# A change to a kernel

A Trainium2 kernel in raw Bass. Each change is traced through the code before it is run; then its result is given, and at the end why.

## The inputs

From the reference program:

~~~python
D_MODEL = 1024
BATCH = 1
SEQ = 512
DEPTH = 1
N_MEM = 256
HEAD_DIM = 64
A_HEADS = 8
A_WIDTH = A_HEADS * HEAD_DIM
IDX_HEADS = 4
IDX_DIM = 64
TOPK_MAX = 256
B_HEADS = 4
B_VDIM = 2 * HEAD_DIM
B_WIDTH = B_HEADS * B_VDIM
MIX_WIDTH = A_WIDTH + B_WIDTH
IN_SIZES = (A_WIDTH, HEAD_DIM, HEAD_DIM, IDX_HEADS * IDX_DIM, IDX_DIM, IDX_HEADS,
            2 * B_HEADS * HEAD_DIM, 2 * B_HEADS * HEAD_DIM, B_WIDTH)
IN_COLS = sum(IN_SIZES)
X_HEADS = 4
X_HEAD_DIM = D_MODEL // X_HEADS
D_FF = 2816
CONV_W = 3
ROPE_THETA = 10000.0
EPS = 1e-6
Q_BLOCK = 128
HG_HEADS = 8
HG_DIM = 128
HG_WIDTH = HG_HEADS * HG_DIM
HG_CHUNK = 32
MLA_HEADS = 8
QK_NOPE = 128
QK_ROPE = 64
QK_DIM = QK_NOPE + QK_ROPE
V_DIM = 128
Q_LORA = 3 * D_MODEL // 8
KV_LORA = D_MODEL // 4
MLA_WIDTH = MLA_HEADS * V_DIM
N_BRANCH = 2
IN_SPLITS = (HG_WIDTH, HG_WIDTH, HG_WIDTH, HG_WIDTH,
             Q_LORA, KV_LORA, QK_ROPE, MLA_WIDTH,
             N_BRANCH * D_MODEL)
IN_COLS_2 = sum(IN_SPLITS)
def setup_inputs(seed=0):
    out = dict(first_inputs(seed))
    for name, value in second_inputs(seed + 1).items():
        if name != "x":
            out[name + "_2"] = value
    return out
def setup_inputs(seed=0):
    import zlib
    import numpy as np
    out = dict(_drawn_inputs(seed))
    spreads = {}
    factors = {'g_qa': 8.0,
     'g_ka': 8.0,
     'g_qb': 4.534,
     'g_kb': 4.815,
     'lam_q1': 6.18,
     'lam_k1': 8.0,
     'g_xattn': 8.0,
     'g_mem': 8.0,
     'g_xq': 8.0,
     'g_xk': 8.0,
     'g_ffn': 3.823,
     'conv_b': 5.629,
     'norm_g_2': 7.658,
     'b_gate_2': 8.0,
     'lb_logits_2': 8.0,
     'hg_norm_g_2': 29.887,
     'q_a_g_2': 8.0,
     'kv_a_g_2': 8.0,
     'final_norm_g_2': 7.716,
     'lam_k2': 2.925}
    for name, (base, spread) in spreads.items():
        noise = np.random.default_rng([zlib.crc32(name.encode()), seed]).standard_normal(out[name].shape)
        drawn = base * np.exp(spread * noise) if base else spread * noise
        out[name] = __import__('jax').numpy.asarray(drawn.astype(out[name].dtype))
    for name, factor in factors.items():
        out[name] = (out[name] * factor).astype(out[name].dtype)
    return out
~~~

## The kernel

This version passes the check below. Parts that the changes do not touch are left out, as marked.

~~~python
import math
from contextlib import ExitStack
import concourse.bass as bass
from concourse import mybir
F32 = mybir.dt.float32
F32R = mybir.dt.float32r
I32 = mybir.dt.int32
ALU = mybir.AluOpType
ACT = mybir.ActivationFunctionType
AX = mybir.AxisListType
P = 128
D = 1024
DC = D // P
SEQ = 512
TB = SEQ // P
N_MEM = 256
MB = N_MEM // P
BANKS = 8
BANK = 512
EPS = 1e-6
# ... lines 21 to 24 left out
X_HEADS, X_HEAD = 4, 256
D_FF = 2816
FC = D_FF // P
CONV_W = 3
LAMBDA_INIT = 0.8 - 0.6 * math.exp(-0.3 * 0)
HG_HEADS, HG_CHUNK = 8, 32
MLA_HEADS, NOPE, PE_DIM, V_DIM = 8, 128, 64, 128
Q_LORA, KV_LORA = 384, 256
# ... lines 33 to 38 left out
class Weights:
    RAW, SPLIT, SIZE = 2, 3, 2048
    def __init__(self, nc, ctx):
        sb = lambda name, n, dt: ctx.enter_context(nc.sbuf_tensor(name, [P, n, self.SIZE], dt))
# ... lines 43 to 45 left out
        sem = lambda name: ctx.enter_context(nc.semaphore(name))
# ... lines 47 to 50 left out
        self.tiles = []
# ... lines 52 to 57 left out
        before = self.need[-self.RAW] if len(self.tiles) >= self.RAW else 0
        self.tiles.append((chunks, cols, pieces))
        self.need.append(before + 16 * len(pieces))
    def plan_rows(self, w, k_chunks, col_tiles, per=4):
# ... lines 62 to 68 left out
    def view(self, ring, i, slots):
        kn, n, _ = self.tiles[i]
        return ring[:, i % slots, 0:kn * n].rearrange("p (k n) -> p k n", k=kn)
    def load_upto(self, sp, last):
        while self.n_loaded <= min(last, self.last()):
# ... lines 74 to 77 left out
            for k, c0, n, src in self.tiles[i][2]:
                dst = raw[:, :, :] if k is None else raw[:, k, c0:c0 + n]
                if k is not None and len(src.shape) == 3:
                    dst = dst.rearrange("p (h c) -> p h c", h=src.shape[1])
                sp.dma_start(dst, src).then_inc(self.loaded[i % self.RAW], 16)
            self.n_loaded += 1
    def round_upto(self, act, last):
        while self.n_rounded <= min(last, self.last()):
            i = self.n_rounded
            act.wait_ge(self.loaded[i % self.RAW], self.need[i])
            if i >= self.SPLIT:
                act.wait_ge(*self.used_at[i - self.SPLIT])
            act.activation(self.view(self.hi, i, self.SPLIT), self.view(self.raw, i, self.RAW),
                           ACT.Copy).then_inc(self.rounded, 1)
            self.n_rounded += 1
    def split_upto(self, pool, last):
        while self.n_split <= min(last, self.last()):
            i = self.n_split
            pool.wait_ge(self.rounded, i + 1)
            pool.tensor_tensor(self.view(self.lo, i, self.SPLIT), self.view(self.raw, i, self.RAW),
                               self.view(self.hi, i, self.SPLIT).bitcast(F32),
                               ALU.subtract).then_inc(self.split, 1)
            self.n_split += 1
# ... lines 101 to 106 left out
    def release(self, ins, sem=None, value=None):
        if sem is None:
            self.n_used += 1
            ins.then_inc(self.used, 1)
            sem, value = self.used, self.n_used
        self.used_at.append((sem, value))
class Core:
    def __init__(self, nc, ctx):
        self.nc = nc
        self.w = Weights(nc, ctx)
        self.bank = [ctx.enter_context(nc.psum_tensor(f"bank{i}", [P, BANK], F32))
                     for i in range(BANKS)]
        sem = lambda name: ctx.enter_context(nc.semaphore(name))
        self.ready = sem("product_ready")
        self.freed = sem("product_read")
# ... lines 122 to 126 left out
    def sem(self, name):
        self.n_sems += 1
        s = self.nc.alloc_semaphore(name=f"{name}_{self.n_sems}")
        self.sems.append(s)
        return s
# ... lines 132 to 135 left out
    def bank_of(self, g):
        return self.bank[self.first_bank + g % (BANKS - self.first_bank)]
# ... lines 138 to 141 left out
    def products_by_rows(self, pe, g, *args, **kw):
        for g in self.product_steps(pe, g, *args, **kw):
            pass
        return g
    def product_steps(self, pe, g, k_chunks, col_tiles, rows=TB, per=4, x0=0, columns=None):
# ... lines 147 to 176 left out
    def copy_steps(self, act, g, k_chunks, jobs, rows=TB, per=4):
# ... lines 178 to 180 left out
        for target, tiles in jobs:
            at = 0
# ... lines 183 to 197 left out
    def copy_group(self, act, g, dst, n):
        self.wait_group(act, g)
        act.activation(dst, self.bank_of(g)[:, 0:n], ACT.Copy).then_inc(self.freed, 1)
    def products_by_columns(self, pe, g, k_chunks, cols, x0=0, columns=None):
        hi, lo = self.w.take(pe, k_chunks, cols)
        for c in range(cols // P):
            self.wait_bank(pe, g)
            for k in range(k_chunks):
                if columns is not None and c == 0:
                    pe.wait_ge(columns.remainder, k + 1)
# ... lines 208 to 216 left out
    def stage(self, ctx, first_bank=0):
        self.first_bank = first_bank
        self.groups_at_start = self.groups
        self.tile0 = self.w.n_taken
        return ctx.enter_context(self.nc.Block())
    def ahead(self, n_tiles):
        return self.tile0 + n_tiles - 1 + self.w.SPLIT - 1
    def stream(self, block, n_tiles, moves=()):
        last = self.ahead(n_tiles)
        moved = self.sem("moved") if moves else None
        @block.sync
        def _(sp):
            for dst, src in moves:
                sp.dma_start(dst, src).then_inc(moved, 16)
            self.w.load_upto(sp, last + self.w.RAW)
            if moves:
                sp.wait_ge(moved, 16 * len(moves))
        @block.gpsimd
        def _(pool):
            self.w.split_upto(pool, last)
    def wait_group(self, eng, g):
        eng.wait_ge(self.ready, self.groups_at_start + g + 1)
def paced(steps, rounds):
    for _ in steps:
        for _round in range(rounds):
            yield
def together(*generators):
    running = list(generators)
    while running:
        running = [g for g in running if next(g, running) is not running]
        yield
class Turn:
    def __init__(self, eng, sem):
        self.eng, self.sem, self.n = eng, sem, 0
# ... lines 251 to 257 left out
def transfer(core, block, moves):
    if not moves:
        return
    moved = core.sem("moved")
    @block.sync
    def _(sp):
        for dst, src in moves:
            sp.dma_start(dst, src).then_inc(moved, 16)
# ... lines 266 to 277 stand in the diff
        if norm is not None:
# ... lines 279 to 300 stand in the diff
        act.wait_ge(self.mean, 1)
        act.activation(self.rms, self.ss, ACT.Sqrt).then_inc(self.rooted, 1)
    def scalar(self, act):
        if self.norm is not None:
            self.scalar_norm(act)
        self.scalar_round(act)
    def scalar_round(self, act):
        for c in range(self.chunks):
            act.wait_ge(self.turned, c + 1)
            act.activation(self.core.xh[:, self.x0 + c, 0:self.rows * P],
                           self.bank(c)[:, 0:self.rows * P], ACT.Copy,
                           scale=1.0 if self.gain is None else self.gain[:, c:c + 1])\
               .then_inc(self.rounded, 1)
    def vector_norm(self, dve):
        dve.wait_ge(self.squared, self.rows)
        dve.tensor_scalar(self.ss, self.ss, 1.0 / self.width, EPS, ALU.mult, ALU.add)\
           .then_inc(self.mean, 1)
        dve.wait_ge(self.rooted, 1)
        dve.reciprocal(self.rstd, self.rms).then_inc(self.mean, 1)
        dve.wait_ge(self.mean, 2)
        for tb in range(self.rows):
            dve.tensor_scalar(self.y[:, tb, 0:self.width], self.src[:, tb, :],
                              self.rstd[:, tb:tb + 1], None, ALU.mult).then_inc(self.scaled, 1)
    def vector(self, dve):
        if self.norm is not None:
            self.vector_norm(dve)
        self.vector_split(dve)
    def vector_split(self, dve):
        for c in range(self.chunks):
            dve.wait_ge(self.rounded, c + 1)
            hi = self.core.xh[:, self.x0 + c, 0:self.rows * P].bitcast(F32)
            lo = self.core.xl[:, self.x0 + c, 0:self.rows * P]
            bank = self.bank(c)[:, 0:self.rows * P]
            if self.gain is None:
                dve.tensor_tensor(lo, bank, hi, ALU.subtract).then_inc(self.remainder, 1)
            else:
                dve.scalar_tensor_tensor(lo, bank, self.gain[:, c:c + 1], hi,
                                         ALU.mult, ALU.subtract).then_inc(self.remainder, 1)
def to_columns(core, *args, **kw):
    with ExitStack() as ctx:
        block = core.stage(ctx)
        columns = Columns(core, *args, **kw)
        @block.tensor
        def _(pe):
            columns.tensor(pe)
        @block.scalar
        def _(act):
            columns.scalar(act)
        @block.vector
        def _(dve):
            columns.vector(dve)
class RowNorm:
    def __init__(self, core, x, y, small, gain=None):
        self.core, self.x, self.y, self.gain = core, x, y, gain
        self.added, self.at_start = core.freed, core.groups_at_start
        self.ss, self.mean, self.rms, self.rstd = (
            small[:, 0:8], small[:, 8:12], small[:, 12:16], small[:, 16:20])
        self.warm = small[:, 20:21]
        self.squared, self.halfway, self.meaned, self.rooted, self.inverse, self.scaled = (
            core.sem(n) for n in ("squared", "halfway", "mean", "rooted", "inverse", "scaled"))
    def scalar(self, act, half):
        for tb in range(TB):
# ... lines 363 to 365 left out
            act.activation(self.y[:, tb, cols], self.x[:, tb, cols], ACT.Square,
                           accum_out=self.ss[:, g:g + 1]).then_inc(self.squared, 1)
# ... lines 368 to 385 left out
    def vector_scale(self, dve, tb):
        dve.wait_ge(self.rooted, tb + 1)
        rstd = self.rstd[:, tb:tb + 1]
# ... lines 389 to 396 left out
def add_groups(core, dve, target, norm=None):
    for g in range(2 * TB):
        half, tb = divmod(g, TB)
# ... lines 400 to 410 left out
def turn_heads(core, moves, gains=None, transfers=()):
    with ExitStack() as ctx:
        turned, by_act, by_dve = (core.sem(n) for n in ("turned", "copied_act", "copied_dve"))
        block = core.stage(ctx)
        transfer(core, block, transfers)
        @block.tensor
        def _(pe):
            for g, (src, blocks, _) in enumerate(moves):
                if g >= BANKS:
                    pe.wait_ge((by_act, by_dve)[g % 2], (g - BANKS) // 2 + 1)
                for tb in range(blocks):
                    ins = pe.transpose(core.bank[g % BANKS][:, tb * P:(tb + 1) * P], src(tb),
                                       core.ident[:, :])
                ins.then_inc(turned, 1)
        @block.scalar
        def _(act):
            for g in range(0, len(moves), 2):
                act.wait_ge(turned, g + 1)
                act.activation(moves[g][2], core.bank[g % BANKS][:, 0:moves[g][1] * P], ACT.Copy,
                               scale=1.0 if gains is None or gains[g] is None else gains[g]).then_inc(by_act, 1)
        @block.vector
        def _(dve):
            for g in range(1, len(moves), 2):
                dve.wait_ge(turned, g + 1)
                dve.tensor_scalar(moves[g][2], core.bank[g % BANKS][:, 0:moves[g][1] * P],
                                  1.0 if gains is None or gains[g] is None else gains[g], None, ALU.mult)\
                   .then_inc(by_dve, 1)
def attention(core, units, scale, buf, beside=None, transfers=()):
    probs, turned_sb, small = buf
# ... lines 440 to 446 left out
    with ExitStack() as ctx:
# ... lines 448 to 451 left out
        block = core.stage(ctx, first_bank=0 if beside is None else 6)
        more = beside or {}
        if "tiles" not in more:
            transfer(core, block, transfers)
        @block.tensor
        def _(pe):
            other = more["tensor"](pe) if "tensor" in more else iter(())
            for i in range(n + 3):
# ... lines 460 to 479 left out
                if 0 <= j < n:
                    _, keys, _, values, width, _ = units[j]
# ... lines 482 to 492 left out
        if "tiles" in more:
            core.stream(block, more["tiles"], moves=transfers)
        @block.vector
        def _(dve):
            turn = Turn(dve, finish_step)
            other = more["vector"](dve) if "vector" in more else iter(())
            for i in range(n + 3):
                if i < n:
# ... lines 501 to 504 left out
                    dve.tensor_tensor_reduce(
                        out=probs[:, i % P_SLOTS, 0:keys], in0=S[i % S_RING][:, 0:keys], in1=bias,
                        scale=scale(i) if callable(scale) else scale, scalar=-3.0e38,
# ... lines 508 to 523 left out
        def _(act):
            other = more["scalar"](act) if "scalar" in more else iter(())
            for i in range(n + 3):
                j = i - 2
                if 0 <= j < n:
# ... lines 529 to 532 left out
                    act.activation(turned_sb[:, j % T_SLOTS, 0:keys], T[j % T_RING][:, 0:keys],
                                   ACT.Copy).then_inc(turned_copied, 1)
                if i < n:
# ... lines 536 to 538 left out
                    act.activation(p, p, ACT.Exp, bias=peak[:, i:i + 1],
                                   accum_out=sums[:, i:i + 1]).then_inc(weights_ready, 1)
# ... lines 541 to 543 left out
def add_product(core, source, target, norm=None, final=None):
    with ExitStack() as ctx:
        block = core.stage(ctx)
        columns = Columns(core, *source[0], **source[1])
        rows_norm = RowNorm(core, target, *norm, gain=final and final[0]) if norm else None
        @block.tensor
        def _(pe):
            columns.tensor(pe)
            core.products_by_rows(pe, 0, DC, HALVES, columns=columns)
        if final is None:
            core.stream(block, 4)
        else:
            gain, gain_source, out, out_stored = final
            gain_in = core.sem("gain_in")
            @block.sync
            def _(sp):
                sp.dma_start(gain, gain_source).then_inc(gain_in, 16)
                core.w.load_upto(sp, core.ahead(4) + core.w.RAW)
                for tb in range(TB):
                    sp.wait_ge(rows_norm.scaled, tb + 1)
                    sp.dma_start(out[:, tb, :], rows_norm.y[:, tb, :]).then_inc(out_stored, 16)
                sp.wait_ge(out_stored, 16 * TB)
            @block.gpsimd
            def _(pool):
                core.w.split_upto(pool, core.ahead(4))
        @block.scalar
        def _(act):
            columns.scalar(act)
            core.w.round_upto(act, core.tile0 + 3)
            if rows_norm is not None:
                rows_norm.scalar(act, 0)
            core.w.round_upto(act, core.ahead(4))
            if rows_norm is not None:
                rows_norm.scalar(act, 1)
        @block.vector
        def _(dve):
            columns.vector(dve)
# ... lines 581 to 586 stand in the diff
    x1, x2 = v[:, :, :, 0:HALF], v[:, :, :, HALF:HEAD]
    wide = lambda a: a.unsqueeze(2).to_broadcast([P, rows, heads, HALF])
    t1 = t1[:, 0:rows * heads * HALF].rearrange("p (t h d) -> p t h d", t=rows, h=heads)
    t2 = t2[:, 0:rows * heads * HALF].rearrange("p (t h d) -> p t h d", t=rows, h=heads)
    turn.wait()
    turn(dve.tensor_tensor(t1, x2, wide(sb), ALU.mult))
    turn(dve.tensor_tensor(t2, x1, wide(sa), ALU.mult))
    turn(dve.tensor_tensor(x1, x1, wide(ca), ALU.mult))
# ... lines 595 to 598 left out
    done(dve.tensor_tensor(x2, x2, t2, ALU.add))
    done.wait()
def plan_weights(w, t):
    w.plan_rows(t["w_in"], DC, IN_TILES)
    for name in ("w_xk", "w_xv", "w_out", "w_xq", "w_xo"):
        w.plan_rows(t[name], DC, HALVES)
    for c in range(FC // 2):
        for c0 in (c * 2 * P, D_FF + c * 2 * P):
            w.plan_rows(t["w_ffn_in"], DC, ((c0, 2 * P),), per=DC)
    for k0 in range(0, FC, 4):
        w.plan_rows(t["w_ffn_out"][k0 * P:min(FC, k0 + 4) * P, :], min(4, FC - k0), HALVES)
    w.plan_rows(t["w_in_2"], DC, [(c, 2 * P) for c in range(HQ, HI, 2 * P)], per=DC)
    w.plan_rows(t["w_in_2"], DC, ((HI, 512), (HI + 512, 512)))
    w.plan_rows(t["w_in_2"], DC, ((HZ, 512), (HZ + 512, 512)))
# ... lines 613 to 626 left out
def two_blocks(nc, t, out, x_saved, y_saved, columns_saved, stop=None):
    ctx = ExitStack()
    with ctx:
        sb = lambda name, shape, dt=F32: ctx.enter_context(nc.sbuf_tensor(name, shape, dt))
        core = Core(nc, ctx)
# ... lines 632 to 635 left out
        columns = sb("column_vectors", [P, 160])
        trig = sb("trig", [P, 2, 2 * TB * HALF])
        small = sb("small", [P, 160])
# ... lines 639 to 642 left out
        out_stored = ctx.enter_context(nc.semaphore("out_stored"))
        def view(at, *dims):
            n = 1
            for d in dims:
                n *= d
            a = arena[:, at:at + n]
            if len(dims) == 2:
                return a.rearrange("p (a b) -> p a b", a=dims[0])
            return a
        g_mix, g_xattn, g_mem, g_ffn, g_second = (columns[:, 8 * i:8 * i + 8] for i in range(5))
        conv_w, conv_b = columns[:, 40:106], columns[:, 106:128]
        q_a_gain, kv_a_gain, lb_logits = columns[:, 128:131], columns[:, 131:133], columns[:, 133:149]
# ... lines 655 to 670 left out
        with ExitStack() as c:
# ... lines 672 to 677 left out
            def _(sp):
                core.w.load_upto(sp, 1)
                sp.wait_ge(made, 1)
                at = 0
# ... lines 682 to 689 left out
                at = 0
# ... lines 691 to 737 left out
            def _(pe):
                pe.wait_ge(made, 5)
                pe.wait_ge(loaded, 16 * N_LOADS)
                pe.transpose(core.bank[0][:, 0:P], rows_v[:, 0, :], ident[:, :])
                pe.transpose(core.bank[0][:, P:2 * P], rows_v[:, 1, :], ident[:, :]).then_inc(turned, 1)
# ... lines 743 to 823 left out
        with ExitStack() as c:
            squared, meaned, rooted, step = (core.sem(s) for s in ("squared", "mean", "rooted", "step"))
            rotated, twice, turned, copied, mem_in = (core.sem(s) for s in (
# ... lines 827 to 851 left out
            def _(sp):
                core.w.load_upto(sp, core.tile0 + 9)
                sp.wait_ge(meaned, 7)
                sp.dma_start(mem, t["mem"].rearrange("l (t p) d -> p (l t) d", p=P)).then_inc(mem_in, 16)
                core.w.load_upto(sp, core.ahead(10) + core.w.RAW)
                sp.wait_ge(mem_in, 16)
            @block.gpsimd
            def _(pool):
                core.w.split_upto(pool, core.ahead(10))
            @block.scalar
            def _(act):
                columns.scalar(act)
                for j, target in enumerate(targets):
# ... lines 865 to 876 left out
                    for i in {1: (0,), 2: (1,), 3: (2, 3)}.get(j, ()):
                        n, at = TB * normed_heads[i][1], i % 2 * 32
# ... lines 879 to 887 left out
            def _(dve):
# ... lines 889 to 891 left out
                def finish(j):
                    src, heads = normed_heads[j]
                    n, at = TB * heads, j % 2 * 32
# ... lines 895 to 910 left out
                for j in range(4):
                    src, heads = normed_heads[j]
                    mean = small[:, j % 2 * 32:j % 2 * 32 + TB * heads]
# ... lines 914 to 925 left out
        with ExitStack() as c:
            scored, rectified, step, summed = (core.sem(s) for s in ("scored", "rectified", "step", "summed"))
            block = core.stage(c)
            columns = Columns(core, mem, g_mem, rows=MB, norm=(mem_scratch, small), first_bank=4,
                              bank_wait=lambda pe, c_: pe.wait_ge(rectified, 4 + c_ + 1))
# ... lines 931 to 997 left out
        def memory_product(target, vector, scalar=None):
# ... lines 999 to 1018 left out
        for b in range(TB):
            keys = (b + 1) * P
            for h in range(B_HEADS):
                first = view(11264, 2, P)[:, h % 2, :]
                target = mix[:, b, 512 + h * P:512 + (h + 1) * P]
# ... lines 1024 to 1046 left out
        def norm_steps(dve):
# ... lines 1048 to 1054 left out
            dve.tensor_scalar(mean_b, mean_b, 1.0 / P, EPS, ALU.mult, ALU.add).then_inc(mean_step, 1)
# ... lines 1056 to 1058 left out
            dve.reciprocal(rstd_b, rms_b).then_inc(normed_b, 1)
# ... lines 1060 to 1072 left out
        def key_square_steps(act):
            for i in range(MB * X_HEADS):
# ... lines 1075 to 1077 left out
                act.activation(squares_k[:, i % 4, :], kN[:, tb, h * X_HEAD:(h + 1) * X_HEAD],
                               ACT.Square, accum_out=mean_k[:, i:i + 1]).then_inc(squared_k, 1)
# ... lines 1080 to 1083 left out
            act.activation(rms_k, mean_k, ACT.Sqrt).then_inc(rooted_k, 1)
            yield
        def key_norm_steps(dve):
# ... lines 1087 to 1093 left out
            dve.reciprocal(rstd_k, rms_k).then_inc(normed_k, 1)
# ... lines 1095 to 1109 left out
                units.append(([(qaT[half, h // 2, b * P:(b + 1) * P], kaT[half, 0:keys])], keys, bias,
                              lambda k: mixed[:, k, HEAD:2 * HEAD], HEAD,
                              weighted(mix[:, b, h * HEAD:(h + 1) * HEAD])))
        attention(core, units, HEAD ** -0.5, buffers, transfers=[(x, x_rows)],
                  beside=memory_product(vN, lambda dve: together(norm_steps(dve), key_norm_steps(dve)),
                                        lambda act: together(square_steps(act), key_square_steps(act))))
        normed = view(0, TB, D)
        add_product(core, ((mix,), {}), x, norm=(normed, small))
# ... lines 1118 to 1134 stand in the diff
        with ExitStack() as c:
            squared, meaned, rooted, scaled = (core.sem(s) for s in ("squared", "mean", "rooted", "scaled"))
            block = core.stage(c)
            columns = Columns(core, normed, g_xattn)
            @block.tensor
            def _(pe):
                columns.tensor(pe)
                core.products_by_rows(pe, 0, DC, HALVES, columns=columns)
            core.stream(block, 4)
            @block.scalar
            def _(act):
                columns.scalar(act)
                for g in range(2 * TB):
                    half, tb = divmod(g, TB)
                    if tb == 0:
                        core.w.round_upto(act, core.tile0 + 2 * half + 3)
                    core.wait_group(act, g)
                    for i in range(2):
                        at = tb * X_HEADS + 2 * half + i
                        act.activation(squares[:, g, i * X_HEAD:(i + 1) * X_HEAD],
                                       core.bank_of(g)[:, i * X_HEAD:(i + 1) * X_HEAD], ACT.Square,
                                       accum_out=q_mean[:, at:at + 1]).then_inc(squared, 1)
                act.wait_ge(meaned, 1)
                act.activation(q_rms, q_mean, ACT.Sqrt).then_inc(rooted, 1)
                core.w.round_upto(act, core.ahead(4))
            @block.vector
            def _(dve):
                columns.vector(dve)
                for g in range(2 * TB):
                    half, tb = divmod(g, TB)
                    dve.wait_ge(squared, 2 * g + 2)
                    dve.tensor_copy(qN[:, tb, half * 512:(half + 1) * 512], core.bank_of(g)[:, :])\
                       .then_inc(core.freed, 1)
                dve.tensor_scalar(q_mean, q_mean, 1.0 / X_HEAD, EPS, ALU.mult, ALU.add)\
                   .then_inc(meaned, 1)
                dve.wait_ge(rooted, 1)
                dve.reciprocal(q_scale, q_rms).then_inc(scaled, 1)
                dve.wait_ge(scaled, 1)
                dve.tensor_scalar(q_scale, q_scale, X_HEAD ** -0.5, None, ALU.mult).then_inc(scaled, 1)
        turn_heads(core, [(lambda tb, q=q: kN[:, tb, q * P:(q + 1) * P], MB, kT[:, q, :])
                          for q in range(DC)] +
                         [(lambda tb, q=q: qN[:, tb, q * P:(q + 1) * P], TB, qT[:, q, :])
                          for q in range(DC)],
                   gains=[xqk_gain[:, q % 2:q % 2 + 1] for q in range(DC)] + [None] * DC)
# ... lines 1179 to 1194 left out
        with ExitStack() as c:
# ... lines 1196 to 1201 left out
            def _(pe):
                columns.tensor(pe)
                for i in range(2 * PAIRS):
                    core.products_by_columns(pe, 2 * i, DC, 2 * P, columns=None if i else columns)
            core.stream(block, 2 * PAIRS)
            @block.scalar
            def _(act):
                columns.scalar(act)
                for i in range(PAIRS):
                    core.w.round_upto(act, core.tile0 + 2 * i + 2)
                    for k in range(2):
# ... lines 1213 to 1216 left out
                        act.activation(conv[:, k, :], core.bank[(4 * i + k) % BANKS][:, :], ACT.Identity,
                                       scale=conv_w[:, 2 * FC + ch:2 * FC + ch + 1],
# ... lines 1219 to 1249 left out
        with ExitStack() as c:
            rounded, remainder = core.sem("rounded"), core.sem("remainder")
# ... lines 1252 to 1295 left out
            def _(dve):
                for i, (k0, kn) in enumerate(K_GROUPS):
                    for k in range(kn):
                        dve.wait_ge(rounded, k0 + k + 1)
                        part = (slice(None), i % 2 * 4 + k)
                        dve.tensor_tensor(core.xl[part], hidden[:, k0 + k, :],
                                          core.xh[part].bitcast(F32), ALU.subtract)\
                           .then_inc(remainder, 1)
                add_groups(core, dve, x, rows_norm)
        if stop == "ffn":
            return finish_debug(core, x, out, out_stored)
        saved_rows = lambda a: a.rearrange("(t p) d -> p t d", p=P)
        Q, K, KI, KON, V = (view(4096 * i, n, 4096 // n) for i, n in enumerate((8, 8, 8, TB, TB)))
        scratch = view(20480, 6, SEQ)
        state = arena[:, 23552:23552 + HG_HEADS * P].rearrange("p (h v) -> p h v", h=HG_HEADS)
        with ExitStack() as c:
# ... lines 1312 to 1316 left out
            def _(pe):
                columns.tensor(pe)
                for i in range(8):
                    core.products_by_columns(pe, 2 * i, DC, 2 * P, columns=None if i else columns)
            core.stream(block, 8, moves=[(saved_rows(x_saved), x)])
            @block.scalar
            def _(act):
                columns.scalar(act)
                for g in range(16):
# ... lines 1326 to 1330 left out
                    dst = sigmoids[:, g % 2, :] if g < 8 else K[:, g - 8, :]
# ... lines 1332 to 1334 left out
            def _(dve):
                columns.vector(dve)
                for g in range(8):
                    dve.wait_ge(sigmoid, g + 1)
                    dve.tensor_tensor(Q[:, g, :], core.bank[g % BANKS][:, :], sigmoids[:, g % 2, :],
                                      ALU.mult).then_inc(core.freed, 1)
                for h in range(8):
                    dve.wait_ge(sigmoid, 8 + h + 1)
                    dve.tensor_scalar(K[:, h, :], K[:, h, :], lower[:, 8 + h:9 + h], lower[:, h:h + 1],
                                      ALU.mult, ALU.add).then_inc(core.freed, 1)
# ... lines 1345 to 1353 left out
            def _(pe):
                core.products_by_rows(pe, 0, DC, HALVES)
            @block.sync
            def _(sp):
                core.w.load_upto(sp, core.ahead(4) + core.w.RAW)
            @block.gpsimd
            def _(pool):
                pool.memset(keep, 1.0).then_inc(kept, 1)
                pool.wait_ge(kept, 1)
                k2 = keep.rearrange("p (n c) -> p n c", c=HG_CHUNK)
                pool.affine_select(out=k2, in_=k2, compare_op=ALU.not_equal, fill=0.0, base=0,
                                   pattern=[[0, SEQ // HG_CHUNK], [1, HG_CHUNK]], channel_multiplier=0)\
                    .then_inc(kept, 1)
                core.w.split_upto(pool, core.ahead(4))
# ... lines 1368 to 1422 left out
        turn_heads(core, [(lambda tb, h=h: K[:, h, tb * P:(tb + 1) * P], TB,
                           KON[:, :, h * P:(h + 1) * P]) for h in range(HG_HEADS)])
# ... lines 1425 to 1427 left out
        with ExitStack() as c:
# ... lines 1429 to 1433 left out
            def _(pe):
                for tb in range(TB):
# ... lines 1436 to 1452 left out
                    for n in range(C):
                        step = tb * C + n
                        rows = slice(n * HG_CHUNK, (n + 1) * HG_CHUNK)
# ... lines 1456 to 1472 left out
            def _(dve):
# ... lines 1474 to 1478 left out
                def mask(tb):
                    if tb >= 2:
                        dve.wait_ge(intra_done, HG_HEADS * (tb - 1))
                    for g in range(2):
                        dve.wait_ge(scores_in, 2 * tb + g + 1)
                        dst = intra[:, tb % 2, g * BANK:(g + 1) * BANK].rearrange("p (h s) -> p h s", h=4)
# ... lines 1485 to 1500 left out
            def _(act):
                for tb in range(TB):
                    for g in range(2):
                        act.wait_ge(out_ready, 2 * tb + g + 1)
                        act.activation(o[:, tb, g * BANK:(g + 1) * BANK], core.bank[2 + tb % 2 * 2 + g][:, :],
                                       ACT.Copy).then_inc(out_read, 1)
        def gated_product(target, gate_buf, norm=None, moves=()):
            with ExitStack() as c:
                gated, squared, meaned, rooted, normed = (core.sem(s) for s in (
# ... lines 1510 to 1512 left out
                mean, rms, rstd = small[:, 0:n], small[:, 32:32 + n], small[:, 64:64 + n]
                @block.tensor
                def _(pe):
                    core.products_by_rows(pe, 0, DC, HALVES)
                core.stream(block, 4, moves)
                @block.scalar
                def _(act):
                    if norm is not None:
                        for tb in range(TB):
                            act.activation(norm[1][:, tb, :], norm[0][:, tb, :], ACT.Square)\
                               .then_inc(squared, 1)
                        core.w.round_upto(act, core.tile0 + 2)
                        act.wait_ge(meaned, TB + 1)
                        act.activation(rms, mean, ACT.Sqrt).then_inc(rooted, 1)
                    for g in range(2 * TB):
# ... lines 1528 to 1530 left out
                        if g >= 2:
                            act.wait_ge(core.freed, core.groups_at_start + g - 1)
# ... lines 1533 to 1536 left out
                def _(dve):
                    if norm is not None:
                        for tb in range(TB):
                            dve.wait_ge(squared, tb + 1)
                            dve.tensor_reduce(mean[:, tb * HG_HEADS:(tb + 1) * HG_HEADS],
                                              norm[1][:, tb, :].rearrange("p (h d) -> p h d", d=P),
                                              AX.X, ALU.add).then_inc(meaned, 1)
                        dve.wait_ge(meaned, TB)
                        dve.tensor_scalar(mean, mean, 1.0 / P, EPS, ALU.mult, ALU.add)\
                           .then_inc(meaned, 1)
                        dve.wait_ge(rooted, 1)
                        dve.reciprocal(rstd, rms).then_inc(normed, 1)
                        dve.wait_ge(normed, 1)
                        for tb in range(TB):
                            xt = norm[0][:, tb, :].rearrange("p (h d) -> p h d", d=P)
                            r = rstd[:, tb * HG_HEADS:(tb + 1) * HG_HEADS].unsqueeze(2)\
# ... lines 1553 to 1555 left out
                    for g in range(2 * TB):
                        dve.wait_ge(gated, g + 1)
                        tt = target(g % TB, g // TB)
                        gate = gate_buf[:, g % 2, :].rearrange("p (h d) -> p h d", d=P)
                        dve.tensor_tensor(tt, tt, gate, ALU.mult).then_inc(core.freed, 1)
        def rows_of(a):
            return lambda tb, half: a[:, tb, half * 512:(half + 1) * 512]\
                .rearrange("p (h d) -> p h d", d=P)
        borrowed = [(part[:, 0:LORA_CHUNKS, :].bitcast(F32), columns_saved[i])
                    for i, part in enumerate((core.xh, core.xl))]
        gated_product(rows_of(o), view(8192, 2, 512), norm=(o, view(0, TB, D)),
                      moves=[(saved, part) for part, saved in borrowed])
# ... lines 1568 to 1613 stand in the diff
        y_b = qnT
        x = view(14848, TB, D)
        units = []
        for b in range(TB):
            keys = (b + 1) * P
            q_tok = slice(b * P, (b + 1) * P)
            for h in range(MLA_HEADS):
                half = slice((h % 2) * HEAD, (h % 2 + 1) * HEAD)
# ... lines 1622 to 1626 left out
        attention(core, units, (NOPE + PE_DIM) ** -0.5, (view(18944, 3, BANK), view(20480, 2, BANK), small),
                  transfers=[(x, saved_rows(x_saved))] + borrowed)
        gates = arena[:, 4096:12288].rearrange("p (n t d) -> p n t d", n=2, t=TB)
        gate_bias = view(12288, 2 * D)
        y_a = view(18944, TB, D)
        gated_product(lambda tb, half: y_b[:, 4 * half:4 * half + 4, tb * P:(tb + 1) * P],
                      view(4096, 2, 512))
        with ExitStack() as c:
            biased, gated = core.sem("biased"), core.sem("gated")
            block = core.stage(c)
# ... lines 1637 to 1649 stand in the diff
            @block.vector
            def _(dve):
                dve.wait_ge(bias_in, 16)
                for g in range(4 * TB):
                    c_, tb = divmod(g, TB)
                    core.wait_group(dve, g)
                    dve.tensor_tensor(gates[:, c_ // 2, tb, c_ % 2 * 512:(c_ % 2 + 1) * 512],
                                      core.bank[g % BANKS][:, :], gate_bias[:, c_ * 512:(c_ + 1) * 512],
                                      ALU.add).then_inc(core.freed, 1)
            @block.scalar
            def _(act):
                for g in range(4 * TB):
                    c_, tb = divmod(g, TB)
                    if tb == 0:
                        core.w.round_upto(act, core.tile0 + 2 * c_ + 3)
                    act.wait_ge(core.freed, core.groups_at_start + g + 1)
                    part = gates[:, c_ // 2, tb, c_ % 2 * 512:(c_ % 2 + 1) * 512]
                    act.activation(part, part, ACT.Sigmoid).then_inc(gated, 1)
                core.w.round_upto(act, core.ahead(8))
        def gate_product(branch, source, **kw):
            with ExitStack() as c:
                step = core.sem("step")
                block = core.stage(c)
                columns = Columns(core, source, **kw)
                @block.tensor
                def _(pe):
                    columns.tensor(pe)
                    core.products_by_rows(pe, 0, DC, HALVES, columns=columns)
                core.stream(block, 4)
                @block.scalar
                def _(act):
                    columns.scalar(act)
                    core.w.round_upto(act, core.ahead(4))
                @block.vector
                def _(dve):
                    columns.vector(dve)
                    for g in range(2 * TB):
                        core.wait_group(dve, g)
                        part = (slice(None), branch, g % TB, slice(g // TB * 512, (g // TB + 1) * 512))
                        dve.tensor_tensor(gates[part], core.bank[g][:, :], gates[part], ALU.mult)\
                           .then_inc(core.freed, 1)
                        if branch:
                            first = (part[0], 0) + part[2:]
                            dve.wait_ge(core.freed, core.groups_at_start + g + 1)
                            dve.tensor_tensor(gates[first], gates[first], gates[part], ALU.add)\
                               .then_inc(step, 1)
        gate_product(0, y_a, gain=hg_gain.to_broadcast([P, HG_HEADS]))
        gate_product(1, y_b, by_head=True)
        add_product(core, ((gates[:, 0],), {}), x, norm=(view(0, TB, D), small),
                    final=(view(12288, D), t["final_norm_g_2"].partition_broadcast(P),
                           out.rearrange("l (t p) d -> p (l t) d", p=P), out_stored))
        assert core.w.n_taken == len(core.w.tiles)
def finish_debug(core, x, out, out_stored):
    with ExitStack() as c:
        block = core.stage(c)
        @block.sync
        def _(sp):
            sp.dma_start(out.rearrange("l (t p) d -> p (l t) d", p=P), x).then_inc(out_stored, 16)
            sp.wait_ge(out_stored, 16)
INPUTS = ("x mem positions g_mix w_in g_qa g_ka g_qb g_kb lam_q1 lam_k1 lam_q2 lam_k2 w_out g_xattn "
# ... lines 1710 to 1716 stand in the diff
    from concourse.bass_utils import run_bass_kernel_spmd as _run
    nc = _bacc.Bacc("TRN2", target_bir_lowering=False, num_devices=1)
    arrays, aps = {}, {}
    for name in INPUTS:
        a = _np.ascontiguousarray(inputs[name])
        arrays[f"in_{name}"] = a
        ap = nc.dram_tensor(f"in_{name}", a.shape, mybir.dt.from_np(a.dtype), kind="ExternalInput").ap()
        is_matrix = name.startswith("w_")
# ... lines 1725 to 1727 left out
    y_saved = nc.dram_tensor("y_saved", (SEQ, D), F32, kind="Internal").ap()
    columns_saved = [nc.dram_tensor(name, (P, LORA_CHUNKS, SEQ), F32, kind="Internal").ap()
                     for name in ("rounded_saved", "remainder_saved")]
    two_blocks(nc, aps, out, x_saved, y_saved, columns_saved, stop=STOP)
    r = _run(nc, [arrays], core_ids=[0])
    return r.results[0]["out"]
~~~

## The check

Each version is built for the chip and then run in the instruction-level simulator with its race detector on. The run must end, and the outputs must be finite and agree with the reference within bounds. A version can fail by a data race, a semaphore race, a deadlock, NaN or inf, wrong values, a read of memory that it has not written, or a refusal by the build. The simulator fills memory that was never written with NaN and refuses most reads of bytes that still belong to an earlier tile.

## Change 1, to the kernel above

~~~diff
--- before.py
+++ after.py
@@ -266,12 +266,12 @@
         sp.wait_ge(moved, 16 * len(moves))
 class Columns:
     def __init__(self, core, src, gain=None, rows=TB, norm=None, width=D, x0=0, by_head=False,
-                 first_bank=0, bank_wait=None, norm_waits=()):
+                 first_bank=0, bank_wait=None, rows_ready=None):
         self.core, self.src, self.gain, self.rows, self.width = core, src, gain, rows, width
         self.x0, self.by_head, self.norm, self.chunks = x0, by_head, norm, width // P
         self.bank = lambda c: core.bank[(first_bank + c) % BANKS]
         self.bank_wait = bank_wait
-        self.norm_waits = norm_waits
+        self.rows_ready = rows_ready
         self.turned, self.rounded, self.remainder = (core.sem(n) for n in (
             "turned", "rounded", "remainder"))
         self.y = src
@@ -279,22 +279,21 @@
             self.squared, self.mean, self.rooted, self.scaled = (core.sem(n) for n in (
                 "squared", "mean", "rooted", "scaled"))
             self.y, small = norm
+            self.rows_ready = (self.scaled, 0)
             self.ss, self.rms, self.rstd = (small[:, 4 * i:4 * i + rows] for i in range(3))
     def tensor(self, pe):
         for c in range(self.chunks):
             if self.bank_wait is not None:
                 self.bank_wait(pe, c)
             for tb in range(self.rows):
-                if self.norm is not None and c == 0:
-                    pe.wait_ge(self.scaled, tb + 1)
+                if self.rows_ready is not None and c == 0:
+                    pe.wait_ge(self.rows_ready[0], self.rows_ready[1] + tb + 1)
                 rows_in = self.y[:, c, tb * P:(tb + 1) * P] if self.by_head \
                     else self.y[:, tb, c * P:(c + 1) * P]
                 ins = pe.transpose(self.bank(c)[:, tb * P:(tb + 1) * P], rows_in,
                                    self.core.ident[:, :])
             ins.then_inc(self.turned, 1)
     def scalar_norm(self, act):
-        for sem, value in self.norm_waits:
-            act.wait_ge(sem, value)
         for tb in range(self.rows):
             act.activation(self.y[:, tb, 0:self.width], self.src[:, tb, :], ACT.Square,
                            accum_out=self.ss[:, tb:tb + 1]).then_inc(self.squared, 1)
@@ -581,6 +580,32 @@
             if final is not None:
                 dve.wait_ge(gain_in, 16)
             add_groups(core, dve, target, rows_norm)
+class LowRank:
+    def __init__(self, core, small, g0, rows, gain, x0, first_bank, at):
+        self.core, self.g0, self.rows, self.width = core, g0, rows, rows.shape[2]
+        self.squared, self.meaned, self.rooted, self.inverse = (
+            core.sem(s) for s in ("squared", "mean", "rooted", "inverse"))
+        self.ss, self.rms, self.rstd = (small[:, at + 4 * i:at + 4 * i + 4] for i in range(3))
+        self.columns = Columns(core, rows, gain, width=self.width, x0=x0,
+                               first_bank=first_bank,
+                               rows_ready=(core.freed, core.groups_at_start + g0))
+    def square(self, act, tb):
+        self.core.wait_group(act, self.g0 + tb)
+        act.activation(self.rows[:, tb, :], self.core.bank_of(self.g0 + tb)[:, 0:self.width],
+                       ACT.Square, accum_out=self.ss[:, tb:tb + 1]).then_inc(self.squared, 1)
+    def root(self, act):
+        act.wait_ge(self.meaned, 1)
+        act.activation(self.rms, self.ss, ACT.Sqrt).then_inc(self.rooted, 1)
+    def scale(self, dve):
+        dve.wait_ge(self.squared, TB)
+        dve.tensor_scalar(self.ss, self.ss, 1.0 / self.width, EPS, ALU.mult, ALU.add)\
+           .then_inc(self.meaned, 1)
+        dve.wait_ge(self.rooted, 1)
+        dve.reciprocal(self.rstd, self.rms).then_inc(self.inverse, 1)
+        dve.wait_ge(self.inverse, 1)
+        for tb in range(TB):
+            dve.tensor_scalar(self.rows[:, tb, :], self.core.bank_of(self.g0 + tb)[:, 0:self.width],
+                              self.rstd[:, tb:tb + 1], None, ALU.mult).then_inc(self.core.freed, 1)
 def rope(dve, turn, x, heads, tables, t1, t2, rows=TB, done=None):
     ca, cb, sa, sb = tables
     v = x.rearrange("p t (h d) -> p t h d", h=heads)
@@ -1118,17 +1143,6 @@
         if stop == "mixer":
             return finish_debug(core, x, out, out_stored)
         kT = view(10240, DC, N_MEM)
-        def rows_product(n_tiles, k_chunks, target, tiles, moves=()):
-            with ExitStack() as c:
-                block = core.stage(c)
-                @block.tensor
-                def _(pe):
-                    core.products_by_rows(pe, 0, k_chunks, tiles)
-                core.stream(block, n_tiles, moves)
-                @block.scalar
-                def _(act):
-                    for _step in core.copy_steps(act, 0, k_chunks, ((target, tiles),)):
-                        pass
         qN, qT = view(14336, TB, D), view(0, DC, SEQ)
         q_mean, q_rms, q_scale = small[:, 64:80], small[:, 80:96], small[:, 104:120]
         squares = view(4096, 2 * TB, BANK)
@@ -1568,46 +1582,73 @@
         core.recycle()
         qnT, knT, vN = view(0, 8, SEQ), view(4096, 8, SEQ), view(8192, TB, D)
         qpT, kpT = view(12288, 4, SEQ), view(14336, SEQ)
-        cN = view(14848, TB, Q_LORA + KV_LORA + PE_DIM)
+        q_rows, kv_rows = view(17664, TB, Q_LORA), view(14848, TB, KV_LORA)
+        kr, kr_twice = view(15872, TB, PE_DIM), view(21760, TB, P)
         qpN = view(17664, TB, 8 * PE_DIM)
         t1, t2 = view(19712, 1024), view(20736, 1024)
-        kr_twice = view(21760, TB, P)
-        rows_product(4, DC, cN, ((0, 384), (384, 320)), moves=[(saved_rows(y_saved), o)])
-        to_columns(core, cN[:, :, 0:Q_LORA], q_a_gain, norm=(view(17664, TB, Q_LORA), small),
-                   width=Q_LORA)
-        to_columns(core, cN[:, :, Q_LORA:Q_LORA + KV_LORA], kv_a_gain,
-                   norm=(view(17664, TB, KV_LORA), small), width=KV_LORA, x0=3)
         with ExitStack() as c:
-            rotated = core.sem("rotated")
+            rotated, kr_in, y_moved = (core.sem(s) for s in ("rotated", "kr_in", "y_moved"))
             block = core.stage(c)
+            q_part = LowRank(core, small, 0, q_rows, q_a_gain, 0, 0, 0)
+            kv_part = LowRank(core, small, TB, kv_rows, kv_a_gain, 3, 4, 12)
             @block.tensor
             def _(pe):
-                g = core.products_by_columns(pe, 0, 3, 4 * NOPE)
+                g = core.products_by_rows(pe, 0, DC, ((0, Q_LORA), (Q_LORA, KV_LORA + PE_DIM)))
+                q_part.columns.tensor(pe)
+                g = core.products_by_columns(pe, g, 3, 4 * NOPE, columns=q_part.columns)
+                kv_part.columns.tensor(pe)
+                pe.wait_ge(kv_part.columns.remainder, 2)
                 g = core.products_by_columns(pe, g, 3, 4 * NOPE)
                 g = core.products_by_rows(pe, g, 3, ((0, 8 * PE_DIM),))
                 g = core.products_by_columns(pe, g, 2, 8 * NOPE, x0=3)
                 core.products_by_rows(pe, g, 2, HALVES, x0=3)
-            core.stream(block, 6)
+            @block.sync
+            def _(sp):
+                sp.dma_start(saved_rows(y_saved), o).then_inc(y_moved, 16)
+                core.w.load_upto(sp, core.ahead(10) + core.w.RAW)
+                sp.wait_ge(y_moved, 16)
+            @block.gpsimd
+            def _(pool):
+                core.w.split_upto(pool, core.ahead(10))
             @block.scalar
             def _(act):
+                core.w.round_upto(act, core.tile0 + 3)
+                for tb in range(TB):
+                    q_part.square(act, tb)
+                q_part.root(act)
+                core.w.round_upto(act, core.tile0 + 5)
+                for tb in range(TB):
+                    kv_part.square(act, tb)
+                    act.activation(kr[:, tb, :], core.bank_of(TB + tb)[:, KV_LORA:KV_LORA + PE_DIM],
+                                   ACT.Copy).then_inc(kr_in, 1)
+                kv_part.root(act)
+                q_part.columns.scalar_round(act)
+                act.wait_ge(core.freed, core.groups_at_start + 2 * TB)
                 places = [(qnT[:, h, :], 0 if h < 4 else 1) for h in range(8)]
                 places += [(qpN[:, tb, :], 2) for tb in range(TB)]
                 places += [(knT[:, h, :], 3) for h in range(8)]
                 places += [(vN[:, tb, 512 * half:512 * (half + 1)], 4 + half)
                            for half in range(2) for tb in range(TB)]
-                for g, (dst, tile) in enumerate(places):
-                    core.w.round_upto(act, core.tile0 + tile + 2)
-                    core.wait_group(act, g)
-                    act.activation(dst, core.bank[g % BANKS][:, :], ACT.Copy).then_inc(core.freed, 1)
-                core.w.round_upto(act, core.ahead(6))
+                for i, (dst, tile) in enumerate(places):
+                    if i == 4:
+                        kv_part.columns.scalar_round(act)
+                    if i == 12:
+                        act.wait_ge(y_moved, 16)
+                    core.w.round_upto(act, core.tile0 + 4 + tile + 2)
+                    core.copy_group(act, 2 * TB + i, dst, 512)
+                core.w.round_upto(act, core.ahead(10))
             @block.vector
             def _(dve):
                 turn = Turn(dve, rotated)
-                kr = cN[:, :, Q_LORA + KV_LORA:]
+                q_part.scale(dve)
+                dve.wait_ge(kr_in, TB)
+                kv_part.scale(dve)
+                q_part.columns.vector_split(dve)
+                kv_part.columns.vector_split(dve)
                 rope(dve, turn, kr, 1, plain_tables(1), t1, t2)
                 for half in range(2):
                     turn(dve.tensor_copy(kr_twice[:, :, half * HEAD:(half + 1) * HEAD], kr))
-                dve.wait_ge(core.freed, core.groups_at_start + 12)
+                dve.wait_ge(core.freed, core.groups_at_start + 2 * TB + 12)
                 rope(dve, turn, qpN, 8, plain_tables(1), t1, t2)
         turn_heads(core, [(lambda tb, q=q: qpN[:, tb, q * P:(q + 1) * P], TB, qpT[:, q, :])
                           for q in range(4)] + [(lambda tb: kr_twice[:, tb, :], TB, kpT)])
@@ -1637,13 +1678,14 @@
             @block.tensor
             def _(pe):
                 core.products_by_rows(pe, 0, DC, [(0, 512)] * 4)
-            bias_in = core.sem("bias_in")
+            bias_in, y_in = core.sem("bias_in"), core.sem("y_in")
             @block.sync
             def _(sp):
                 sp.dma_start(gate_bias, over_partitions(t["b_gate_2"])).then_inc(bias_in, 16)
+                core.w.load_upto(sp, core.tile0 + 5)
+                sp.dma_start(y_a, saved_rows(y_saved)).then_inc(y_in, 16)
                 core.w.load_upto(sp, core.ahead(8) + core.w.RAW)
-                sp.dma_start(y_a, saved_rows(y_saved)).then_inc(bias_in, 16)
-                sp.wait_ge(bias_in, 32)
+                sp.wait_ge(y_in, 16)
             @block.gpsimd
             def _(pool):
                 core.w.split_upto(pool, core.ahead(8))
@@ -1710,7 +1752,7 @@
           "g_mem w_xq w_xk w_xv w_xo g_xq g_xk g_ffn w_ffn_in conv_w conv_b w_ffn_out norm_g_2 w_in_2 "
           "b_gate_2 lb_logits_2 hg_norm_g_2 q_a_g_2 w_uq_2 kv_a_g_2 w_ukv_2 w_proj_a_2 w_proj_b_2 "
           "w_out_2 final_norm_g_2").split()
-STOP = None
+STOP = "full"
 def kernel(**inputs):
     import numpy as _np
     import concourse.bacc as _bacc
~~~

### Trace

1. Hunks in order.
 - `Columns.__init__`, `tensor`, `scalar_norm`: `norm_waits` goes. `rows_ready=(sem, base)` arrives, and a normed Columns gets `(self.scaled, 0)`.
 - New class `LowRank`: four semaphores, `small` slots, squares and scaling straight from PSUM, and a Columns gated on `core.freed`.
 - `rows_product` is removed.
 - The projection stage: three or more blocks become one with 36 groups and 10 weight tiles. New views are `q_rows`, `kv_rows`, `kr`; `y_saved` is stored by `sp` with `y_moved`.
 - The gate block: `y_a` gets its own `y_in` and an earlier issue.
 - `STOP = "full"`.

2. Does the changed Columns keep the old waits for normed users? The old line waited `self.scaled, tb + 1`. The new one waits `rows_ready[1] + tb + 1` with base 0, which is the same value. No printed caller passes `norm_waits`; the construction in lines 827 to 851 is left out. No printed call to `rows_product` remains.

3. Arena extents, in columns. `kv_rows` is 14848..15872, `kr` 15872..16128, `q_rows` 17664..19200, `t1` 19712..20736, `t2` 20736..21760, `kr_twice` 21760..22272, `qnT` 0..4096, `knT` 4096..8192, `vN` 8192..12288. Among these views the only overlap is `qpN` 17664..19712 over `q_rows`. ACT writes `qpN` at places 8 to 11, after `ready` for groups 16 to 19. PE issues those after the q transposes, and the Trainium skill's TensorE page states that MATMULs complete in program order; a transpose is one. The last read of `q_rows` is therefore finished.

4. Tile and group counts. `products_by_rows` over 8 chunks at per=4 takes tiles 0 to 3 and groups 0 to 7. Then come tile 4 (groups 8–11), tile 5 (12–15), tile 6 (16–19), tile 7 (20–27), and tiles 8 and 9 (28–35). That is 10 tiles, matching `ahead(10)`. `places` holds 8+4+8+8 = 28 entries, and 8+28 = 36 groups. Column widths 384 and 320 equal the old `(0, 384), (384, 320)`, so the planned tiles still match.

5. First trip through PSUM. Groups 0–3 fill banks 0–3 and groups 4–7 fill banks 4–7. ACT squares bank `tb` after `wait_group`. DVE waits `squared` 4, then `rooted`, then `inverse`, and scales banks 0–3, raising `freed` to start+4. Meanwhile ACT may read banks 4–7, which are different banks. In the kv half, could DVE meet ACT's `kr` copies in banks 4–7? `dve.wait_ge(kr_in, TB)` precedes `kv_part.scale(dve)`, and all four squares are waited on too.

6. Transposes over the freed banks. The q Columns writes banks 0, 1, 2. For c=0, tb=0 it waits `freed` ≥ start+1, so DVE has finished with bank 0, and ACT finished earlier through `squared`. By c=1 the wait has reached start+4, covering banks 1 and 2. The kv Columns uses banks 4 and 5 with waits start+5 to start+8.

7. Can group 8 overwrite bank 0 while the q transposes there are still read? `pe.wait_ge(columns.remainder, k + 1)` stands before the k-th product at c=0. Remainder 1 means DVE has read bank 0, and DVE itself waited for ACT's `rounded`. All three remainders are met by the end of group 8, so groups 9 and 10 find banks 1 and 2 idle. For bank 4, `pe.wait_ge(kv_part.columns.remainder, 2)` comes before group 12.

8. `core.xh` and `core.xl` are overwritten in place: chunks 0–2 by q, 3–4 by kv. The wide product reads all eight chunks in groups 0–7. ACT's rounding waits `turned`, set by later PE instructions, so those reads are complete. Groups 8–11 read chunks 0–2 only, so kv rounding during them touches other chunks.

9. Is `freed` open to a mixed wait, being raised by DVE and ACT? The first eight increments are DVE's, in q then kv order. ACT holds at `act.wait_ge(core.freed, core.groups_at_start + 2 * TB)` before its first `copy_group`. PE's transpose waits fall within the DVE eight. The rope wait start+20 means places 0–11 copied, which includes all of `qpN`.

10. Deadlock by hand on ACT. `round_upto(tile0+3)` needs tile 0 used; tiles 0 and 1 were rounded ahead by the previous stage, so groups 0–3 run. `tile0+5` needs tile 2 used, at group 7. `q_part.root` waits DVE, which needs only q squares. `kv_part.root` waits DVE's kv mean, which needs `kr_in`, issued earlier on ACT. `q_part.columns.scalar_round` waits the q transposes, needing only `freed` start+4. Place 0 rounds tile0+6, needing tile 3 used.

11. Middle and last trips. At i=4 ACT rounds kv: its `turned` follows groups 8–11, whose inputs and banks are ready. Then tile0+7 needs tile 4 used. At i=8, tile0+8 needs tile 5, whose groups 12–15 are already copied. At i=12, tile0+9 needs tile 6; at i=20, tile0+10 needs tile 7; at i=24, tile0+11 needs tile 8, group 31, already copied at i=23. PE group 16 needs bank 0 freed by the copy of group 8, which ACT made earlier. No circle appears. The body of `wait_bank` is left out; its use by the other stages fits freed ≥ start+g−7.

12. Does the store of `o` race with early writes? The line assigning `o` is left out. Its normed use excludes 0..4096 (scratch) and 8192..9216 (gate buffer). After K is turned into KON, 4096..8192 is the free region, and `act.wait_ge(y_moved, 16)` at i=12 stands exactly before the first `knT` write there. The semaphore starts fresh and has one DMA, so 16 means all landed.

13. `small`: q occupies 0–11 and kv 12–23, with no sharing. ACT writes squares into `rows` before DVE overwrites them; `squared` orders that. Each of ACT and DVE takes one PSUM tensor input, and `hi` is SBUF, so operands are legal. `rows.shape[2]` is 384 and 256, giving 3 and 2 chunks, matching the gains' 3 and 2 columns.

14. Gate block. `y_a` is 18944..23040; gates end at 12288, the bias at 14336, `x` at 18944. The attention scratch there belonged to an earlier block. `bias_in` 16 now comes from one DMA, and `y_in` is waited before the block ends, ahead of `gate_product(0, y_a)`. Placing it after `load_upto(tile0 + 5)` only waits on weight progress by ACT and Pool. `STOP` "full" matches neither printed stop comparison.

15. Weighing: the riskiest new access is the q transposes and group 8 both reusing bank 0 within one block. The `freed`-based `rows_ready` and `remainder` waits close it. What stays unseen is the exact place of `o` and the hidden Columns caller. No printed line leads to a failure, so a pass is forecast.

Verdict before the run: it passes the check (chance of passing: 85 in 100).

### Result

The version passed the check.

## Why change 1 passed

A near version failed with a semaphore race:

~~~text
SemaphoreRace: SP (I-12389) increments semaphore 145:bias_in_191 from 16 to 32 and is not ordered after DVE (I-12424)'s wait for it >= 16, which can be met by SP (I-12384) (incremented it to 16) and also by this update: on hardware the wait may pass after either.
~~~

From that version to this one:

~~~diff
--- before.py
+++ after.py
@@ -1679,12 +1679,12 @@
             def _(pe):
                 core.products_by_rows(pe, 0, DC, [(0, 512)] * 4)
-            bias_in = core.sem("bias_in")
+            bias_in, y_in = core.sem("bias_in"), core.sem("y_in")
             @block.sync
             def _(sp):
                 sp.dma_start(gate_bias, over_partitions(t["b_gate_2"])).then_inc(bias_in, 16)
                 core.w.load_upto(sp, core.tile0 + 5)
-                sp.dma_start(y_a, saved_rows(y_saved)).then_inc(bias_in, 16)
+                sp.dma_start(y_a, saved_rows(y_saved)).then_inc(y_in, 16)
                 core.w.load_upto(sp, core.ahead(8) + core.w.RAW)
-                sp.wait_ge(bias_in, 32)
+                sp.wait_ge(y_in, 16)
             @block.gpsimd
             def _(pool):
~~~

The near version broke at the gate block's semaphores. DVE starts with `dve.wait_ge(bias_in, 16)`, while SP now issues the `y_a` load early, after `core.w.load_upto(sp, core.tile0 + 5)`. In the near version that load also raised `bias_in`, and its final wait was for 32.

The checker's rule is in the message: the update "from 16 to 32" is "not ordered after DVE (I-12424)'s wait for it >= 16". SP does not wait for the first load's increment before it issues the second either, so either update could satisfy that wait. DVE could then add `gate_bias` before its own DMA had landed. The Trainium skill's DMA page gives the same hazard: two DMAs in flight on one semaphore can fill each other's count.

Here the `y_a` load does `.then_inc(y_in, 16)`, so `bias_in` has one incrementer and 16 means the bias has landed. `sp.wait_ge(y_in, 16)` keeps the block open until `y_a` is in, before `gate_product(0, y_a, ...)`.

The kernel before the change shared `bias_in` too, but issued `y_a` after `load_upto(sp, core.ahead(8) + core.w.RAW)`. Likely those last loads hung on weights used by groups that needed banks DVE had freed after its wait. The wait lines in `load_upto` are left out.

On a chip. No chip run of this version is shown, and a pass in the simulator leaves that open.

The trace in hindsight. Step 14 decided the tested point: "`bias_in` 16 now comes from one DMA". It did not ask what the early issue would do with a shared semaphore, and step 15 ranked bank 0 as riskier.

Step 14 is incomplete in "only waits on weight progress by ACT and Pool", which leaves PE out. Rounding tile0+3 also needs tile0 released, through `act.wait_ge(*self.used_at[i - self.SPLIT])` with `SPLIT` 3, and that release follows PE's products. PE's first groups need no DVE wait, so the early load stays unordered with DVE, as the message shows.

Step 12 rested on the left-out assignment of `o`, step 11 on the left-out body of `wait_bank`. The pass closes both for the simulator.

To carry over. When a DMA is issued earlier and shares a semaphore with another DMA, check that every wait on a lower value is ordered before its increment, or that its increment is ordered after the increments which that wait counts, or that it has a semaphore of its own.
